# A change to a kernel

A Trainium2 kernel in Tile. Each change is traced through the code before it is run; then its result is given, and at the end why.

## The inputs

From the reference program:

~~~python
D_MODEL = 1024
BATCH = 1
SEQ = 256
DEPTH = 1
HEAD_DIM = 64
MIX_WIDTH = D_MODEL
RWKV_WIDTH = MIX_WIDTH // 2
MOBA_WIDTH = MIX_WIDTH - RWKV_WIDTH
RWKV_HEADS = RWKV_WIDTH // HEAD_DIM
MOBA_HEADS = MOBA_WIDTH // HEAD_DIM
DECAY_LORA = max(32, int(round(1.8 * D_MODEL ** 0.5 / 32)) * 32)
AAA_LORA = max(32, int(round(1.8 * D_MODEL ** 0.5 / 32)) * 32)
GATE_LORA = max(32, int(round(0.6 * D_MODEL ** 0.8 / 32)) * 32)
RWKV_LN_EPS = 64e-5
RWKV_PROJ = 3 * RWKV_WIDTH + DECAY_LORA + AAA_LORA + GATE_LORA
MOBA_PROJ = 3 * MOBA_WIDTH
IN_COLS = RWKV_PROJ + MOBA_PROJ
MOBA_BLOCK = 256
MOBA_TOPK = 3
MOBA_QUERY_CHUNK = 16
N_EXPERTS = 32
TOP_K = 4
D_FF = D_MODEL
SWIGLU_LIMIT = 7.0
SWIGLU_ALPHA = 1.702
EXPERT_ROWS = 128
NORM_EPS = 1e-6
N_MIXERS = 2
N_MEM = 256
MEM_HEADS = 4
MEM_HD = 64
SB_HEADS = 12
SB_HD = 64
SB_BLOCK = 128
HG_HEADS = 6
HG_DK = 128
HG_DV = 128
HG_CHUNK = 64
D_FF_2 = 4 * D_MODEL
D_MIX = SB_HEADS * SB_HD + MEM_HEADS * MEM_HD
LN_EPS = 1e-5
def setup_inputs(seed=0):
    out = dict(first_inputs(seed))
    for name, value in second_inputs(seed + 1).items():
        if name != "x":
            out[name + "_2"] = value
    return out
def setup_inputs(seed=0):
    import zlib
    import numpy as np
    out = dict(_drawn_inputs(seed))
    spreads = {}
    factors = {'norm1_g': 3.438,
     'rwkv_w_up': 8.0,
     'rwkv_k_k': 25.269,
     'rwkv_k_a': 3.539,
     'rwkv_ln_g': 18.589,
     'rwkv_ln_b': 45.591,
     'q_norm_g': 8.0,
     'k_norm_g': 8.0,
     'b_router': 30.878,
     'b_gate_up': 62.231,
     'b_down': 64.0,
     'ln_ffn_b_2': 2.782,
     'norm2_g': 4.894}
    for name, (base, spread) in spreads.items():
        noise = np.random.default_rng([zlib.crc32(name.encode()), seed]).standard_normal(out[name].shape)
        drawn = base * np.exp(spread * noise) if base else spread * noise
        out[name] = __import__('jax').numpy.asarray(drawn.astype(out[name].dtype))
    for name, factor in factors.items():
        out[name] = (out[name] * factor).astype(out[name].dtype)
    return out
~~~

## The kernel

This version passes the check below. Parts that the changes do not touch are left out, as marked.

~~~python
import math
from contextlib import ExitStack
import numpy as np
import concourse.bass as bass
import concourse.tile as tile
from concourse.bass import ds
from concourse import mybir
F32 = mybir.dt.float32
F32R = mybir.dt.float32r
BF16 = mybir.dt.bfloat16
I32 = mybir.dt.int32
AF = mybir.ActivationFunctionType
OP = mybir.AluOpType
AX = mybir.AxisListType
PSUM = bass.MemoryType.PSUM
T, D = 256, 1024
NE, CAP = 32, 64
# ... lines 18 to 23 stand in the diff
    n = 0
    for name, w in (("c", 8), ("g1", 8), ("g2", 8), ("mu", 15), ("w0", 4), ("a0", 4), ("kk", 4), ("ka", 4), ("rk", 4),
                    ("lng", 4), ("lnb", 4), ("g3", 8), ("b3", 8), ("qg", 1), ("kg", 1)):
        VC[name] = (n, w)
        n += w
    return n
NV = _cols()
CA = {}
CB = {}
def _consts():
# ... lines 34 to 37 left out
    a = [
        ("ident", p == f),
        ("ones", np.ones((128, 128))),
        ("lt", p < f),
        ("ngt", -1.0 * (p > f)),
        ("nones", -np.ones((128, 128))),
        ("neg", np.where(p < f, 0.0, -1e30)),
        ("iota", np.broadcast_to(f % 64, (128, 128))),
        ("sel32", p % 32 == np.arange(32)[None, :]),
# ... lines 47 to 50 left out
    b = [
# ... lines 52 to 57 left out
        ("blk16", same16),
        ("e16", p % 16 == np.arange(16)[None, :]),
# ... lines 60 to 64 left out
    for lst, col in ((a, CA), (b, CB)):
# ... lines 66 to 69 left out
        out.append(np.ascontiguousarray(np.concatenate([v.astype(np.float32) for _, v in lst], 1)))
# ... lines 71 to 74 left out
class InOrder:
    def __init__(self, tc, last=None):
        self.tc, self.last = tc, last
    def _keep(self, i):
        if self.last is not None:
# ... lines 80 to 84 left out
    def matmul(self, *a, **k):
        return self._keep(self.tc.nc.tensor.matmul(*a, **k))
    def transpose(self, *a, **k):
        return self._keep(self.tc.nc.tensor.transpose(*a, **k))
class Kernel:
    def __init__(self, tc, A, out):
        self.tc, self.nc, self.A, self.out = tc, tc.nc, A, out
        self.ne = NE
        self.es = ExitStack()
    def pool(self, name, bufs=1, side=None, es=None, **kw):
        return (es or self.es).enter_context(self.tc.tile_pool(name=name, bufs=bufs, side=side, **kw))
    def psum(self, name="ps", chain=False):
        return (self.ppr if chain else self.pps).tile([128, 512], F32, tag="ps", name=name)
    def stream(self, src, rows, cols, pool=None, pieces=1):
        t = (pool or self.ring).tile([128, 4096], F32, tag="w", name="w")
        v = t[:, :rows * cols].rearrange("p (k f) -> p k f", k=rows)
        n = rows // pieces
        for i in range(0, rows, n):
            self.last_dma = self.nc.sync.dma_start(v[:, i:i + n], src[:, i:i + n]).ins
        return v
    def split(self, pool, src, n, name, eng):
        hi = pool.tile([128, n], F32R, tag=name + "h", name=name + "h")
        lo = pool.tile([128, n], F32R, tag=name + "l", name=name + "l")
        self.nc.scalar.activation(hi, src, AF.Copy)
        eng.tensor_tensor(lo, src, hi.bitcast(F32), op=OP.subtract)
        return hi, lo
    def run(self):
        with self.es:
# ... lines 113 to 117 left out
            with ExitStack() as ep:
# ... lines 119 to 122 left out
                with self.tc.issue_after(self.last_chunk):
                    self.w3 = [self.stream(w_in[:, :, c * 512:(c + 1) * 512], 8, 512) for c in range(2)]
# ... lines 125 to 129 left out
    def setup(self):
# ... lines 131 to 146 left out
        self.gate2 = cp.tile([128, D], F32, tag="gate2", name="gate2")
# ... lines 148 to 153 left out
    def v(self, name, i=None):
        o, w = VC[name]
        return self.vec[:, o:o + w] if i is None else self.vec[:, o + i:o + i + 1]
    def k(self, name):
        o, w = CA[name]
        return self.ca[:, o:o + w]
# ... lines 160 to 164 left out
    def rsqrt(self, out, src, eps=None, scale=1.0, refine=None):
        ACT, DVE = self.nc.scalar, self.nc.vector
        w = out.shape[1]
        if eps is None:
            ACT.activation(out, src, AF.Ln, scale=scale)
        else:
            ACT.activation(out, src, AF.Ln, bias=self.eps(eps)[:out.shape[0]], scale=scale)
        ACT.activation(out, out, AF.Exp, scale=-0.5)
        if refine:
            m = refine.tile([128, 2, w], F32, tag=f"nwt{w}", name="nwt", bufs=2)
            DVE.tensor_scalar(m[:, 0], src, scale, eps, op0=OP.mult, op1=OP.add)
# ... lines 176 to 188 left out
    def expert_bias(self, pool):
        nc, A = self.nc, self.A
        ACT, DVE = nc.scalar, nc.vector
        DVE.tensor_copy(self.selb, self.k("sel32")[0:96])
# ... lines 193 to 195 left out
        for i in range(3):
            r = slice(32 * i, 32 * i + 32)
            ACT.activation(self.bgu[r], t[r], AF.Copy)
            if i < 2:
                DVE.tensor_tensor(t[32 * i + 32:32 * i + 64], t[r], self.bgu[r], op=OP.subtract)
    def phase1(self):
        nc, tc, A = self.nc, self.tc, self.A
        PE, ACT, DVE, POOL = nc.tensor, nc.scalar, nc.vector, nc.gpsimd
        ident, x1, xm, rs = self.k("ident"), self.x1, self.xm, self.rs
        right = lambda name, es, bufs=1: self.pool(name, bufs=bufs, side="right", es=es)
        e1s, e2s, e3s, eL, eA = (ExitStack() for _ in range(5))
        p1 = right("p1", e1s)
        for e in (1e-6, 64e-5, 1e-5):
            self.eps(e)
        scw = self.gate2[:, 0:512].rearrange("p (k m) -> p k m", k=8)
        POOL.memset(scw, 0.0)
        sg = p1.tile([128, 8], F32, tag="sg", name="sg")
# ... lines 213 to 224 stand in the diff
                w = self.stream(A["w_ada"][:, i * 512:(i + 1) * 512].rearrange("(k p) f -> p k f", p=128), 8, 512)
                for k in range(8):
                    j = k % 4
                    PE.matmul(ps[32 * j:32 * j + 32, :], scw[:, k, 32 - i:64 - i], w[:, k, :],
                              start=n == 0 and 0 < k < 4, stop=n == len(cis) - 1 and k >= 4, skip_group_check=True)
# ... lines 230 to 257 stand in the diff
            for j in range(4):
                PE.matmul(ps[:, 4 * j:4 * j + 4], r[:, cols(j)], self.k("sel32")[:, i0:i0 + 4], start=True,
                          stop=True, skip_group_check=True)
# ... lines 261 to 268 stand in the diff
        self.rsqrt(rs, ss, 1e-6, 1.0 / D, p1)
        for a in range(2):
            DVE.tensor_scalar(xn[:, a], x1[:, a], rs[:, a:a + 1], None, op0=OP.mult)
        xT = []
        for k in range(8):
            if k % 2 == 0:
                ps = self.psum("xt", chain=True)
# ... lines 276 to 278 left out
            xT.append(o)
        ic = lambda t: t.rearrange("p (i j) -> p i j", j=4)
        scale1, shift1 = (p1.tile([128, 8], F32, tag=n, name=n) for n in ("scale1", "shift1"))
# ... lines 282 to 286 left out
        big = lambda n: (pe2 if n in ("gv", "rT", "vT") else pe3).tile([128, 4, T], F32, tag=n, name=n)
        X, Y = lend(0), lend(1)
        eH = ExitStack()
        ph = right("ph", eH)
        hh = ph.tile([128, 8, T], F32R, tag="hh", name="hh")
        hl = ph.tile([128, 8, T], F32R, tag="hl", name="hl")
        for g in range(2):
            pv = ada_col(ra if g == 0 else ada_rows((1, 3)), 0)
# ... lines 295 to 297 left out
            for k in range(4 * g, 4 * g + 4):
                hf = pxn.tile([128, T], F32, tag="hf", name="hf", bufs=4)
                if k % 2:
                    ACT.activation(hf, xT[k], AF.Identity, scale=scale1[:, k:k + 1], bias=shift1[:, k:k + 1])
                else:
                    DVE.tensor_scalar(hf, xT[k], scale1[:, k:k + 1], shift1[:, k:k + 1], op0=OP.mult, op1=OP.add)
                ACT.activation(hh[:, k], hf, AF.Copy)
                (POOL if k % 2 else DVE).tensor_tensor(hl[:, k], hf, hh[:, k].bitcast(F32), op=OP.subtract)
# ... lines 306 to 311 left out
        def wsplit(pool, src, ncols):
            nsp[0] += 1
            return self.split(pool, src, ncols, "ws", POOL if nsp[0] % 4 == 0 else DVE)
        def dense_T(src, ncols, tiles, consume):
            w = self.stream(src, 8, ncols)
            banks = [self.psum("pj") for _ in range((len(tiles) + 1) // 2)]
            for k in range(8):
                wh, wl = wsplit(pws, w[:, k, :], ncols)
                for i, (c0, m) in enumerate(tiles):
                    o = banks[i // 2][:m, (i % 2) * 256:(i % 2) * 256 + 256]
                    PE.matmul(o, wh[:, c0:c0 + m], hh[:, k], start=k == 0 and i % 2 == 0, stop=False,
                              skip_group_check=True)
                    PE.matmul(o, wh[:, c0:c0 + m], hl[:, k], start=False, stop=False, skip_group_check=True)
                    PE.matmul(o, wl[:, c0:c0 + m], hh[:, k], start=False, stop=k == 7, skip_group_check=True)
            for i, (c0, m) in enumerate(tiles):
                consume(i, banks[i // 2][:m, (i % 2) * 256:(i % 2) * 256 + 256], m)
        def dense_N(src, consume, then=lambda: None):
            w = self.stream(src, 8, 512)
# ... lines 330 to 341 left out
        omu = p1.tile([128, 15], F32, tag="omu", name="omu")
        DVE.tensor_scalar(omu, self.v("mu"), -1.0, 1.0, op0=OP.mult, op1=OP.add)
        pms = [pa.tile([128, T + 1], F32, tag=f"pm{i}", name=f"pm{i}") for i in range(3)]
        for t in pms:
            POOL.memset(t[:, 0:1], 0.0)
        npm = [0]
        def shift_mix(dst, ps, m, mi):
            pm = pms[npm[0] % 3]
            npm[0] += 1
            ACT.activation(pm[:m, 1:T + 1], ps, AF.Copy, scale=self.v("mu", mi)[:m])
            DVE.scalar_tensor_tensor(dst, ps, omu[:m, mi:mi + 1], pm[:m, 0:T], op0=OP.mult, op1=OP.add)
        xwa = pa.tile([128, T], F32, tag="xwa", name="xwa")
        xg = pa.tile([80, 2, T], F32, tag="xg", name="xg")
# ... lines 355 to 365 left out
        for dst, rows, col in ((sig, slice(0, 64), "w0"), (av, slice(64, 128), "a0")):
            for h in range(2):
                ps = self.psum("lo", chain=True)
                for j in range(2):
                    m = 2 * h + j
                    PE.matmul(ps[:, j * 256:(j + 1) * 256], wua[rows, m * 128:(m + 1) * 128], xwa[rows], start=True,
                              stop=True)
                    ACT.activation(dst[:, m], ps[:, j * 256:(j + 1) * 256], AF.Sigmoid, bias=self.v(col, m))
        for h in range(2):
            ps = self.psum("g", chain=True)
# ... lines 376 to 380 left out
            ACT.activation(gv[:, 2 * h:2 * h + 2].rearrange("p a b -> p (a b)"), ps, AF.Copy)
        rT, kT, vT = big("rT"), X[:, 2], big("vT")
        four = [(128 * i, 128) for i in range(4)]
        for dst, c0, mi in ((kT, 512, 4), (rT, 0, 0), (vT, 1024, 8)):
            dense_T(w_in[:, :, c0:c0 + 512], 512, four,
                    lambda i, ps, m, dst=dst, mi=mi: shift_mix(dst[:, i], ps, m, mi + i))
# ... lines 387 to 391 left out
        aT, bT, ktT, rtT, prod = sig, av, kn, G, rT
        ge = p1.tile([128, 4, 4], F32, tag="ge", name="ge")
        oka = p1.tile([128, 4], F32, tag="oka", name="oka")
# ... lines 395 to 397 left out
        for g in ((0, 2), (2, 4)):
# ... lines 399 to 402 left out
            for j, m in enumerate(ms):
                ACT.activation(sq[:, j * 256:(j + 1) * 256], kT[:, m], AF.Square, scale=self.v("kk", m))
            ps = self.psum("n2", chain=True)
# ... lines 406 to 408 left out
            for j, m in enumerate(ms):
                DVE.scalar_tensor_tensor(kn[:, m], kT[:, m], self.v("kk", m), sq[:, j * 256:(j + 1) * 256],
                                         op0=OP.mult, op1=OP.mult)
            kf = tmp("kf")
            for j, m in enumerate(ms):
                ACT.activation(kf[:, j * 256:(j + 1) * 256], av[:, m], AF.Identity, scale=self.v("ka", m),
                               bias=oka[:, m:m + 1])
            DVE.tensor_tensor(fl(kT, g), fl(kT, g), kf, op=OP.mult)
            e1, e2, e3 = tmp("e1"), tmp("e2"), tmp("e3")
            ACT.activation(e1, fl(G, g), AF.Exp, scale=-DECAY_C)
            DVE.tensor_copy(ge[:, g[0]:g[1]], e1.rearrange("p (a c t) -> p a c t", a=2, c=4)[:, :, :, 63])
            ACT.activation(e2, fl(G, g), AF.Exp, scale=DECAY_C)
            POOL.tensor_tensor(e3, fl(G, g), fl(sig, g), op=OP.subtract)
            ACT.activation(e3, e3, AF.Exp, scale=-DECAY_C)
# ... lines 423 to 425 left out
            POOL.tensor_tensor(fl(ktT, g), fl(kT, g), e2, op=OP.mult)
            POOL.tensor_tensor(fl(rtT, g), fl(rT, g), e1, op=OP.mult)
        eL.close()
        eB, eC = ExitStack(), ExitStack()
        pb = self.pool("pb", es=eB)
        blk16, e16, idd = self.kb("blk16"), self.kb("e16"), self.kb("idd")
        v4 = lambda ap: ap.rearrange("p (h q) -> p h q", h=4)
        h8 = lambda t: t.rearrange("p (h d) -> p h d", h=8)
        bc = lambda m, n: self.kb(m)[:, None, :].to_broadcast([128, n, 128])
# ... lines 435 to 437 left out
        def pairs(lhs, rhs, tt, name):
            for p in range(2):
                r = slice(64 * p, 64 * p + 64)
                ps = self.psum(name, chain=True)
                for m in range(4):
                    PE.matmul(ps[:, m * 128:(m + 1) * 128], lhs[r, m, tt], rhs[r, m, tt], start=True, stop=True,
                              skip_group_check=True)
                yield p, v4(ps)
        def sub(s):
            tt = slice(s * 128, s * 128 + 128)
            L16 = pb.tile([128, 8, 128], F32, tag="L16", name="L16")
            Lof = pb.tile([128, 8, 128], F32, tag="Lof", name="Lof", bufs=2)
# ... lines 450 to 484 stand in the diff
        DVE.tensor_scalar(qg, self.v("qg"), 0.125, None, op0=OP.mult)
        pq = right("pq", eH)
        turn = []
        def qk_norm(dst, gain):
            def f(a, ps):
                qs = pq.tile([128, 512], F32, tag="mqs", name="mqs", bufs=2)
                ACT.activation(qs, ps, AF.Copy)
# ... lines 492 to 497 left out
                DVE.tensor_tensor(h8(qs), h8(qs), r2[:, :, None].to_broadcast([128, 8, 64]), op=OP.mult)
                turn.append((dst, gain, a, qs))
            return f
        def turned():
            for dst, gain, a, qs in turn:
                pt = self.psum("mt")
                for m in range(4):
                    PE.transpose(pt[:, m * 128:(m + 1) * 128], qs[:, m * 128:(m + 1) * 128], ident)
                ACT.activation(dst[:, :, a * 128:(a + 1) * 128], pt.rearrange("p (m t) -> p m t", m=4), AF.Copy,
                               scale=gain)
            turn.clear()
        dense_N(w_in[:, :, 1824:2336], qk_norm(qn, qg))
        dense_N(w_in[:, :, 2336:2848], qk_norm(kn2, self.v("kg")), turned)
# ... lines 511 to 517 stand in the diff
        with tc.issue_after(self.last_dma):
            for c in range(4):
                r = slice(256 * c, 256 * c + 256)
                nc.sync.dma_start(wr[:, 2 * c:2 * c + 2], A["w_router"][r].rearrange("(p k) e -> p k e", k=2))
                nc.sync.dma_start(sc2[:, 2 * c:2 * c + 2], A["norm2_g"][r].rearrange("(p k) -> p k", k=2))
            nc.sync.dma_start(cvec, A["b_router"].partition_broadcast(128))
        pv = ada_col(r1, 6, by_run)
        DVE.scalar_tensor_tensor(ic(sc2), pv[:, 2:4], 1.0, ic(sc2), op0=OP.add, op1=OP.mult)
        DVE.tensor_copy(ic(sh2), pv[:, 0:2])
        ps = self.psum("cv")
        for k in range(8):
            PE.matmul(ps[:, 0:NE], sh2[:, k:k + 1].to_broadcast([128, 128]), wr[:, k], start=k == 0, stop=k == 7)
# ... lines 530 to 536 stand in the diff
            tt = slice(s * 128, s * 128 + 128)
            nat = {}
            R = (Y[:, 3] if s else kT).rearrange("p m t -> p (m t)").rearrange("p (h a j) -> p h a j", h=8, a=2)
            for n, src in (("v", vT), ("a", aT), ("b", bT), ("k", ktT)):
                if n in ("b", "k"):
                    d = pb1.tile([128, 4, 128], F32, tag="dc", name="dc")
                    for m in range(4):
                        DVE.tensor_tensor(d[:, m].rearrange("p (c t) -> p c t", c=2),
                                          src[:, m, tt].rearrange("p (c t) -> p c t", c=2),
                                          ge[:, m, 2 * s:2 * s + 2, None].to_broadcast([128, 2, 64]), op=OP.mult)
                ps = self.psum("tr", chain=True)
                for m in range(4):
                    PE.transpose(ps[:, m * 128:(m + 1) * 128], d[:, m] if n in ("b", "k") else src[:, m, tt], ident)
                if n == "a":
                    ACT.activation(R[:, :, 0, :], h8(ps), AF.Copy)
                else:
                    t = pb1.tile([128, 512], F32, tag=f"n{n}", name=f"n{n}", bufs=2 if n == "b" else 1)
                    ACT.activation(t, ps, AF.Copy)
                    nat[n] = t
            Lak, Lrk = big4("Lak"), big4("Lrk")
            Lrb = (pb1 if s else pb).tile([128, 8, 128], F32, tag="Lrb" if s else "L16", name="Lrb")
            for dst, l, r, mk in ((Lak, ktT, aT, "mak"), (Lrk, ktT, rtT, "mrk"), (Lrb, bT, rtT, "mrk")):
                for p, ps in pairs(l, r, tt, "lk"):
                    DVE.tensor_tensor(par(dst, p), ps, bc(mk, 4), op=OP.mult)
            ps = self.psum("lv", chain=True)
            for h in range(8):
                PE.matmul(ps[:, h * 64:(h + 1) * 64], Lak[:, h], nat["v"][:, h * 64:(h + 1) * 64], start=True,
                          stop=True, skip_group_check=True)
            ACT.activation(R[:, :, 1, :], h8(ps), AF.Copy)
            ps = self.psum("yv", chain=True)
            for h in range(8):
                PE.matmul(ps[half(h), (h // 2) * 128:(h // 2) * 128 + 128], nat["v"][:, h * 64:(h + 1) * 64], Lrk[:, h],
                          start=True, stop=True, skip_group_check=True)
            ACT.activation(yr[:, :, tt], v4(ps), AF.Copy)
            for c in range(2):
                if 2 * s + c > 2:
                    break
                cr = slice(64 * c, 64 * c + 64)
                ps = self.psum("zk", chain=True)
                for h in range(8):
                    hc = slice(h * 64, (h + 1) * 64)
                    PE.matmul(ps[half(h), (h // 2) * 64:(h // 2) * 64 + 64], nat["k"][cr, hc], nat["v"][cr, hc],
                              start=True, stop=True, skip_group_check=True)
                z = zs[2 * s + c] = pb1.tile([128, 256], F32, tag=f"z{2 * s + c}", name="z")
# ... lines 581 to 594 stand in the diff
            for hf in range(2):
                for dst, l, r in ((Ft, Lof, D2), (Rp, D2, R2)):
                    ps = self.psum("f", chain=True)
                    for h in range(4):
                        PE.matmul(ps[:, h * 128:(h + 1) * 128], l[:, 4 * hf + h], r[:, 4 * hf + h], start=True,
                                  stop=True, skip_group_check=True)
                    ACT.activation(dst[:, 4 * hf:4 * hf + 4], v4(ps), AF.Copy)
            U = Rp
            for it in range(3):
                Un = big4("U")
                for hf in range(2):
                    hsl = slice(4 * hf, 4 * hf + 4)
                    ps = self.psum("u", chain=True)
                    for h in range(4):
                        PE.matmul(ps[:, h * 128:(h + 1) * 128], Ft[:, 4 * hf + h], U[:, 4 * hf + h], start=True,
                                  stop=True, skip_group_check=True)
                    DVE.tensor_tensor(Un[:, hsl], v4(ps), Rp[:, hsl], op=OP.add)
# ... lines 612 to 614 left out
        py, yq = {}, []
        for s in range(2):
            parts2[s] = sub2(s)
        for s in range(2):
            nb, R, Lrb = parts2[s]
            tt = slice(s * 128, s * 128 + 128)
            U = solve(s)
            for c in range(2):
# ... lines 623 to 626 left out
                pz = self.psum("z", chain=True)
                for h in range(8):
                    hc = slice(h * 64, (h + 1) * 64)
                    PE.matmul(pz[half(h), (h // 2) * 64:(h // 2) * 64 + 64], nb[cr, hc], U[cr, h, 64:128],
                              start=h < 2, stop=False, skip_group_check=True)
                    if ch:
                        PE.matmul(pz[half(h), 256 + (h // 2) * 64:256 + (h // 2) * 64 + 64], U[cr, h, 0:64], nb[cr, hc],
                                  start=False, stop=True, skip_group_check=True)
                z = zs[ch]
                DVE.tensor_tensor(z, z, pz[:, 0:256], op=OP.add)
                if ch:
                    M = pb1.tile([128, 4, 64], F32, tag=f"M{ch}", name="M")
                    dg = pb1.tile([128, 4, 64], F32, tag="dg", name="dg")
                    POOL.tensor_tensor(dg, idd[:, None, :].to_broadcast([128, 4, 64]),
                                       ge[:, :, ch:ch + 1].to_broadcast([128, 4, 64]), op=OP.mult)
                    DVE.tensor_tensor(M, v4(pz[:, 256:512]), dg, op=OP.add)
                    pst = self.psum("state", chain=True)
                    for h in range(8):
                        PE.matmul(pst[half(h), (h // 2) * 64:(h // 2) * 64 + 64], M[half(h), h // 2],
                                  S[half(h), (h // 2) * 64:(h // 2) * 64 + 64], start=True, stop=True,
                                  skip_group_check=True)
                    DVE.tensor_tensor(z, z, pst[:, 0:256], op=OP.add)
                S = z
                yq.append((ch + 1, S))
            ps = self.psum("rp", chain=True)
            for h in range(8):
                PE.matmul(ps[half(h), (h // 2) * 128:(h // 2) * 128 + 128], U[:, h, 0:64], Lrb[:, h], start=True,
                          stop=True, skip_group_check=True)
            DVE.tensor_tensor(rtT[:, :, tt], v4(ps), rtT[:, :, tt], op=OP.add)
            py[s] = self.psum("y", chain=True)
            for h in range(8):
                PE.matmul(py[s][half(h), (h // 2) * 128:(h // 2) * 128 + 128], U[:, h, 64:128], Lrb[:, h], start=h < 2,
                          stop=False, skip_group_check=True)
            while yq and yq[0][0] // 2 == s:
                n, S_ = yq.pop(0)
                for h in range(8):
                    o = (h // 2) * 128 + (n % 2) * 64
                    PE.matmul(py[s][half(h), o:o + 64], S_[half(h), (h // 2) * 64:(h // 2) * 64 + 64],
                              rtT[half(h), h // 2, n * 64:(n + 1) * 64], start=False, stop=True, skip_group_check=True)
# ... lines 666 to 670 left out
        def moba_soft(hd):
            hp, h = hd // 2, hd % 2
            sl = slice(64 * h, 64 * h + 64)
            sc = self.psum("sc")
            PE.matmul(sc[:, 0:128], qn[sl, hp, 0:128], kn2[sl, hp, 0:128], start=True, stop=True)
            PE.matmul(sc[:, 128:384], qn[sl, hp, 128:256], kn2[sl, hp, 0:256], start=True, stop=True)
            s = sm[hd] = pmb.tile([128, 384], F32, tag="s", name="s")
            DVE.scalar_tensor_tensor(s, dist, 2.0 ** -(hd + 1), sc[:, 0:384], op0=OP.mult, op1=OP.add)
            st = pmb.tile([128, 6], F32, tag="st", name="st")
            for a, f in enumerate(parts_):
# ... lines 681 to 683 left out
            for a, f in enumerate(parts_):
                DVE.tensor_scalar(s[:, f], s[:, f], st[:, 4 + a:5 + a], None, op0=OP.mult)
        def moba_out(hd):
# ... lines 687 to 694 left out
            ACT.activation(pT, pt_[:, 0:384], AF.Copy)
# ... lines 696 to 698 left out
            if h:
                ACT.activation(ym[:, hp], po.pop(hp)[:, 0:256], AF.Copy)
# ... lines 701 to 711 left out
        self.wos = [self.stream(A["w_out"][:, c * 512:(c + 1) * 512].rearrange("(k p) f -> p k f", p=128), 8, 512)
# ... lines 713 to 716 left out
        gate = pwo.tile([128, D], F32, tag="gate", name="gate", bufs=1)
        eN = ExitStack()
        pc = right("pc", eN)
        for s in range(2):
            tt = slice(s * 128, s * 128 + 128)
            y = yr[:, :, tt]
            ps = self.psum("mean", chain=True)
# ... lines 724 to 728 left out
            ps = self.psum("var", chain=True)
            PE.matmul(ps, BM, sq, start=True, stop=True)
            self.rsqrt(sq, ps, 64e-5)
            pb_ = self.psum("bon", chain=True)
            for m in range(4):
                PE.matmul(pb_[:, m * 128:(m + 1) * 128], PB, prod[:, m, tt], start=True, stop=True,
                          skip_group_check=True)
# ... lines 736 to 744 left out
        def w_out(ks):
            todo = []
            for k in ks:
                yh, yl = self.split(pwo, ym[:, k - 4] if k > 3 else yr[:, k], T, "yo", DVE)
                for c in range(2):
                    wh, wl = wsplit(pwo, self.wos[c][:, k, :], 512)
                    todo += [(a, c, k, yh, yl, wh, wl) for a in range(2)]
                if k == 2:
                    continue
                for a, c, k, yh, yl, wh, wl in sorted(todo, key=lambda t: t[:2] if k == 3 else 0):
                    tt = slice(a * 128, (a + 1) * 128)
                    PE.matmul(po[c][a], yh[:, tt], wh, start=k == 4, stop=False)
                    PE.matmul(po[c][a], yl[:, tt], wh, start=False, stop=False)
# ... lines 758 to 766 stand in the diff
        eR = ExitStack()
        self.prp = right("pr", eR)
        for a in range(2):
            for c in range(2):
                cs = slice(c * 512, (c + 1) * 512)
                t = self.prp.tile([128, 512], F32, tag="gx", name="gx", bufs=2)
                DVE.tensor_tensor(t, po[c][a], gate[:, cs], op=OP.mult)
# ... lines 774 to 776 left out
            self.rsqrt(rs[:, a:a + 1], ss[:, a:a + 1], 1e-6, 1.0 / D, p1)
# ... lines 778 to 780 left out
        for a in range(2):
            POOL.tensor_copy(x1[:, a], xm[:, a])
# ... lines 783 to 787 left out
    def choose(self, a, wrs, cvec):
        nc = self.nc
        PE, ACT, DVE = nc.tensor, nc.scalar, nc.vector
        x1, rs, ident, pr = self.xm, self.rs, self.k("ident"), self.prp
        x1T = pr.tile([128, 8, 128], F32, tag=f"x1T{a}", name="x1T")
        for k in range(0, 8, 4):
            ps = self.psum("x1t", chain=k > 3)
# ... lines 795 to 797 left out
            if k:
                ACT.activation(x1T[:, k:k + 4], o, AF.Copy)
# ... lines 800 to 802 left out
        ps = self.psum("lg")
# ... lines 804 to 814 left out
        DVE.tensor_tensor(mask, lg, zap, op=OP.not_equal)
        self.lgs = getattr(self, "lgs", []) + [(lg, ng)]
    def rank(self):
        nc, pr, mask, W, Rm = self.nc, self.prp, self.mask, self.W, self.Rm
        PE, ACT, DVE = nc.tensor, nc.scalar, nc.vector
        for a in range(2):
            ps = self.psum("rk")
            PE.matmul(ps[:, 0:NE], self.k("lt"), mask[:, a], start=True, stop=a == 0)
            if a:
                PE.matmul(ps[:, 0:NE], self.k("ones"), mask[:, 0], start=False, stop=True)
# ... lines 825 to 827 left out
        for a, (lg, ng) in enumerate(self.lgs):
# ... lines 829 to 832 left out
    def count(self, pool):
        nc = self.nc
        ps = self.psum("ct")
        for a in range(2):
            nc.tensor.matmul(ps[:, 0:NE], self.k("ones"), self.mask[:, a], start=a == 0, stop=a == 1)
# ... lines 838 to 840 left out
        self.most = nc.values_load(self.cmax[0:1, 0:1], min_val=0, max_val=T)
    def overflow(self):
        nc, tc, A, ident = self.nc, self.tc, self.A, self.k("ident")
        PE, ACT, DVE, POOL = nc.tensor, nc.scalar, nc.vector, nc.gpsimd
        x1, xm = self.x1, self.xm
        with tc.If(self.most > CAP):
            with tc.tile_pool(name="pof", bufs=1) as pool:
# ... lines 848 to 850 left out
                with tc.For_i(0, NE, 1) as e:
# ... lines 852 to 865 left out
                    def weights(name, rows, cols):
                        w = pool.tile([128, 512], F32, tag="w", name="wo", bufs=2)
                        nc.sync.dma_start(w, A[name][ds(e, 1), rows, cols].rearrange("e p f -> p (e f)"))
                        return w
                    for a in range(2):
                        DVE.tensor_scalar(act, xm[:, a], self.rs[:, a:a + 1], None, op0=OP.mult)
                        turned(True)
                        for i in range(2):
# ... lines 874 to 888 left out
                            ACT.activation(s, g, AF.Sigmoid, scale=1.702)
# ... lines 890 to 897 left out
                        for i in range(2):
                            hs = slice(i * 512, (i + 1) * 512)
                            y = pool.tile([128, 512], F32, tag="y", name="oyy")
                            DVE.scalar_tensor_tensor(y, py[i], we[:, a:a + 1], self.gate2[:, hs], op0=OP.mult,
# ... lines 902 to 907 left out
    def issue(self, upto):
        A = self.A
        while self.issued < min(upto, 6 * self.ne):
            i = self.issued
            e, j = divmod(i, 6)
            pool = self.slot(i, lambda p: e < self.ne - 1 or p is not self.ring)
            if j < 4:
                g = A["w_gate_up"][e][256 * j:256 * (j + 1)].rearrange("(p k) f -> p k f", k=2)
                w = self.stream(g, 2, 2048, pool)
            else:
                d = A["w_down"][e][512 * (j - 4):512 * (j - 3)].rearrange("(p k) f -> p k f", k=4)
                w = self.stream(d, 4, 1024, pool, 4 if i == 6 * self.ne - 1 else 1)
# ... lines 920 to 922 left out
    def experts(self):
        nc, A = self.nc, self.A
        PE, ACT, DVE, POOL = InOrder(self.tc), nc.scalar, nc.vector, nc.gpsimd
# ... lines 926 to 931 left out
        POOL.dma_start(bd, A["b_down"])
        def bias_down():
            wt = pool.tile([32, T], F32, tag="wt", name="wt", bufs=1)
# ... lines 935 to 937 left out
            ACT.activation(wt, ps[0:32, 0:T], AF.Copy)
            DVE.tensor_tensor(bd, bd, self.gate2[0:32], op=OP.mult)
# ... lines 940 to 945 left out
        def gather(e):
# ... lines 947 to 956 left out
            for kk in range(0, 8, 4):
                ps = self.psum("ga")
                for k in range(4):
                    for a in range(2):
                        PE.matmul(ps[:, k * 128:(k + 1) * 128], xm[:, a, by_run(kk + k)], s[:, a],
                                  start=a == 0, stop=a == 1, skip_group_check=True)
                for k in range(4):
# ... lines 964 to 967 left out
                    else:
                        ACT.activation(xe[:, kk + k], o, AF.Identity, scale=g, bias=b)
# ... lines 970 to 973 left out
            swt = pool.tile([128, T], F32, tag="swt", name="swt")
            ACT.activation(swt, ps[:, 0:T], AF.Copy)
# ... lines 976 to 979 left out
        def gate_up(e, ws):
            xe = st[e & ~1][0][:, :, 64 * (e & 1):64 * (e & 1) + 64]
            pg, pu = self.psum("pg"), self.psum("pu")
            for p, off in ((pg, 0), (pu, 1024)):
                for h in range(2):
                    c = off + 512 * h
                    PE.matmul(p[64 * h:64 * h + 64, :], self.selb[:, e:e + 1].to_broadcast([96, 64]),
# ... lines 987 to 994 left out
            for c in cuts(e):
                ACT.activation(cut(s, c), cut(pg, c), AF.Sigmoid, scale=1.702)
# ... lines 997 to 1000 left out
        def down(e, act, ws):
            at = pool.tile([128, 4, 2, 64], F32, tag="at", name="at")
            for c in cuts(e):
# ... lines 1004 to 1006 left out
                ACT.activation(at[:, c], ps[:, c.start * 128:c.stop * 128].rearrange("p (j h s) -> p j h s", h=2, s=64),
                               AF.Copy)
# ... lines 1009 to 1017 left out
            for h in range(2):
                hs = slice(h * 512, (h + 1) * 512)
                DVE.tensor_tensor(st[e & ~1][2][r, hs], py[64 * h:64 * h + 64], self.gate2[64 * h:64 * h + 64, hs],
# ... lines 1021 to 1048 left out
    def memory_streams(self):
        nc, A = self.nc, self.A
        at = 6 * (self.ne - ME + 3)
        for until in (1 << 20, at - 0.5):
            self.slot(until, lambda p: p is self.ring)
# ... lines 1054 to 1057 left out
        w = self.stream(A["w_mem_kv_2"].rearrange("(k p) f -> p k f", p=128), 8, 512)
        self.mem = mem, w
    def memory_kv(self, pool):
        nc, A, ident = self.nc, self.A, self.k("ident")
        PE, ACT, DVE, POOL = nc.tensor, nc.scalar, nc.vector, nc.gpsimd
        mem, w = self.mem
        pk, pv = self.psum("mk"), [self.psum("mv") for _ in range(2)]
        for k in range(8):
# ... lines 1066 to 1068 left out
            m2 = pool.tile([128, 2 * T], F32R, tag="mhl", name="mhl", bufs=1)
            mh, ml = m2[:, 0:T], m2[:, T:2 * T]
            ACT.activation(mh, ps[:, 0:T], AF.Copy)
            DVE.tensor_tensor(ml, ps[:, 0:T], mh.bitcast(F32), op=OP.subtract)
            w2 = pool.tile([128, 1024], F32R, tag="bd", name="wml", bufs=2)
            wh, wl = w2[:, 0:512], w2[:, 512:1024]
            ACT.activation(wh, w[:, k], AF.Copy)
            (POOL if k % 2 else DVE).tensor_tensor(wl, w[:, k], wh.bitcast(F32), op=OP.subtract)
            for m in range(2):
                o = pk[:, m * 256:(m + 1) * 256]
                ws = slice(m * 128, (m + 1) * 128)
                PE.matmul(o, wh[:, ws], mh, start=k == 0 and m == 0, stop=False, skip_group_check=True)
                PE.matmul(o, wh[:, ws], ml, start=False, stop=False, skip_group_check=True)
                PE.matmul(o, wl[:, ws], mh, start=False, stop=k == 7, skip_group_check=True)
# ... lines 1083 to 1087 left out
        ACT.activation(self.kmT, pk.rearrange("p (a b) -> p a b", a=2), AF.Copy)
        for a in range(2):
            ACT.activation(self.vmm[:, a], pv[a][:, 0:256], AF.Copy)
    def phase3(self):
        nc, tc, A, ident = self.nc, self.tc, self.A, self.k("ident")
        PE, ACT, DVE, POOL = nc.tensor, nc.scalar, nc.vector, nc.gpsimd
# ... lines 1094 to 1099 left out
        def wsplit(src, n=512):
            nsp[0] += 1
            return self.split(pw, src, n, "w3", POOL if nsp[0] < 9 or nsp[0] % 4 == 0 else DVE)
        def transposed(src, gain=None, bias=None):
            xh = pc.tile([128, 8, T], F32R, tag="xh", name="xh3")
            xl = pc.tile([128, 8, T], F32R, tag="xl", name="xl3")
            for k in range(0, 8, 2):
                ps = self.psum("x3t", chain=k % 4 > 0)
# ... lines 1108 to 1123 left out
                eng = POOL if gain is not None and k % 4 else DVE
# ... lines 1125 to 1145 left out
        kT = pa.tile([128, 6, T], F32, tag="kT", name="kT3")
# ... lines 1147 to 1248 left out
        def mem_soft(hd):
            hp, h = hd // 2, hd % 2
            sl = slice(64 * h, 64 * h + 64)
            sc = self.psum("ms")
# ... lines 1253 to 1401 left out
    A = {n: nc.dram_tensor(n, v.shape, mybir.dt.from_np(v.dtype), kind="ExternalInput").ap()
         for n, v in arrays.items()}
# ... lines 1404 to 1408 left out
~~~

## The check

Each version is built for the chip and then run in the instruction-level simulator with its race detector on. The run must end, and the outputs must be finite and agree with the reference within bounds. A version can fail by a data race, a semaphore race, a deadlock, NaN or inf, wrong values, a read of memory that it has not written, or a refusal by the build. The simulator fills memory that was never written with NaN and refuses most reads of bytes that still belong to an earlier tile. Tile gives a tile its slot at its first write; tiles of one tag take their slots in the order in which the code first writes them, while other ready work may be reordered; a deadlock over slots is found when the kernel is built.

## Change 1, to the kernel above

~~~diff
--- before.py
+++ after.py
@@ -18,6 +18,7 @@
 DECAY_C = math.exp(-0.5)
 BIG = 3.0e38
 SIG_MAX = 1.0 / (1.0 + math.exp(-1.702 * 7.0))
+SB = 15
 NP, B4, NZ, ME = 4, 5, 5, 12
 VC = {}
 def _cols():
@@ -213,12 +214,13 @@
         ACT.activation(sg, self.v("c"), AF.Sigmoid)
         DVE.tensor_tensor(scw[:, :, 32], sg, self.v("c"), op=OP.mult)
         bada = self.gate2[0:13, 512:1024]
+        POOL.memset(bada[0:1], 0.0)
         nc.sync.dma_start(bada[1:13], A["b_ada"])
         self.xs = ExitStack()
         lent = [self.pool(n, es=self.xs) for n in ("rx", "ry")]
         lend = lambda i: lent[i].tile([128, 4096], F32, tag="w", name="lent").rearrange("p (i m t) -> p i m t", i=4, m=4)
         pxn = self.pool("pxn", es=eL)
-        def ada_rows(cis):
+        def ada_rows(cis, tag="ar"):
             ps = self.psum("ada")
             PE.matmul(ps[0:32, :], ident[0:13, 1:33], bada, start=True, stop=False, skip_group_check=True)
             for n, i in enumerate(cis):
@@ -230,28 +232,12 @@
                 if i == 0:
                     nc.sync.dma_start(x1, A["x"].rearrange("(a p) d -> p a d", p=128))
                     self.expert_bias(pxn)
-            r = p1.tile([128, 512], F32, tag="ar", name="ar")
+            r = p1.tile([128, 512], F32, tag=tag, name="ar")
             ACT.activation(r, ps, AF.Copy)
             return r
-        gacc = p1.tile([128, 4, 512], F32, tag="gacc", name="gacc")
-        sc = scw[:, :, 32]
-        def gate_rows():
-            for q, i in enumerate((4, 5, 10, 11)):
-                w = self.stream(A["w_ada"][:, i * 512:(i + 1) * 512].rearrange("(k p) f -> p k f", p=128), 8, 512)
-                o, eng = gacc[:, q], POOL if q % 2 else DVE
-                for k in range(8):
-                    c = sc[:, k:k + 1]
-                    if eng is DVE and k:
-                        DVE.scalar_tensor_tensor(o, w[:, k], c, o, op0=OP.mult, op1=OP.add)
-                    else:
-                        eng.tensor_scalar(w[:, k] if k else o, w[:, k], c, None, op0=OP.mult)
-                        if k:
-                            eng.tensor_tensor(o, w[:, k], o, op=OP.add)
-                r = slice(32 * q, 32 * q + 1)
-                eng.tensor_tensor(o[r], o[r], self.gate2[r, 512:1024], op=OP.add)
-        def gate_bc(q):
+        def gate_bc(i):
             ps = self.psum("adab", chain=True)
-            PE.matmul(ps, self.k("ones"), gacc[:, q], start=True, stop=True)
+            PE.matmul(ps, self.k("sel32")[:, i:i + 1].to_broadcast([128, 128]), rg, start=True, stop=True)
             return ps
         def ada_col(r, i0, cols=lambda j: slice(j * 128, (j + 1) * 128)):
             ps = self.psum("adac")
@@ -261,8 +247,6 @@
             return ps[:, 0:16].rearrange("p (j i) -> p i j", i=4)
         xn = pxn.tile([128, 2, D], F32, tag="xn", name="xn")
         ss = p1.tile([128, 2], F32, tag="ss", name="ss")
-        for q, i in enumerate((4, 5, 10, 11)):
-            nc.gpsimd.dma_start(self.gate2[32 * q:32 * q + 1, 512:1024], A["b_ada"][i:i + 1])
         ra = ada_rows((0, 2))
         for a in range(2):
             ACT.activation(xn[:, a], x1[:, a], AF.Square, accum_out=ss[:, a:a + 1])
@@ -450,35 +434,33 @@
             for p, ps in pairs(aT, bT, tt, "lab"):
                 DVE.tensor_tensor(par(L16, p), ps, bc("m16", 4), op=OP.mult)
                 DVE.tensor_tensor(par(Lof, p), ps, bc("moff", 4), op=OP.mult)
-            Lc = pb.tile([128, 8, 16], F32, tag=f"Lc{s}", name="Lc")
             ps = self.psum("lc", chain=True)
             for h in range(8):
                 PE.matmul(ps[:, h * 16:(h + 1) * 16], L16[:, h], e16, start=True, stop=True, skip_group_check=True)
-            ACT.activation(Lc.rearrange("p h q -> p (h q)"), ps[:, 0:128], AF.Copy)
-            Tc = pb.tile([128, 8, 16], F32, tag=f"Tc{s}", name="Tc")
-            POOL.tensor_copy(Tc, e16[:, None, :].to_broadcast([128, 8, 16]))
-            return Lof, Lc, Tc
-        def invert(s, r):
-            Lof, Lc, Tc = parts[s]
-            if r % 4 == 0:
-                rows[s] = self.psum("row", chain=True)
-                for q in range(r, min(r + 4, 15)):
-                    if s == 0:
-                        sel[q] = pb.tile([128, 128], F32, tag="sel", name="sel", bufs=5)
-                        POOL.tensor_scalar(sel[q], blk16, e16[:, q:q + 1], None, op0=OP.mult)
-                    PE.matmul(rows[s][:, (q % 4) * 128:(q % 4) * 128 + 128], sel[q], Lc.rearrange("p h q -> p (h q)"),
-                              start=True, stop=True, skip_group_check=True)
+            ACT.activation(Lc[:, s].rearrange("p h q -> p (h q)"), ps[:, 0:128], AF.Copy)
+            return Lof
+        Lc, Tc = (pb.tile([128, 2, 8, 16], F32, tag=n, name=n) for n in ("Lc", "Tc"))
+        POOL.tensor_copy(Tc.rearrange("p s h q -> p (s h) q"), e16[:, None, :].to_broadcast([128, 16, 16]))
+        sel = []
+        for q in range(15):
+            sel.append(pb.tile([128, 128], F32, tag="sel", name="sel", bufs=SB))
+            POOL.tensor_scalar(sel[q], blk16, e16[:, q:q + 1], None, op0=OP.mult)
+        def invert(r):
+            if r % 2 == 0:
+                rows[0] = self.psum("row", chain=True)
+                for q in range(r, min(r + 2, 15)):
+                    PE.matmul(rows[0][:, (q % 2) * 256:(q % 2) * 256 + 256], sel[q],
+                              Lc.rearrange("p s h q -> p (s h q)"), start=True, stop=True, skip_group_check=True)
             n = 15 - r
-            t = pb.tile([128, 8, 16], F32, tag=f"tq{s}", name="tq")
-            o = (r % 4) * 128
-            DVE.tensor_tensor(t[:, :, 0:n], rows[s][:, o:o + 128].rearrange("p (h q) -> p h q", h=8)[:, :, r + 1:16],
-                              Tc[:, :, r:r + 1].to_broadcast([128, 8, n]), op=OP.mult)
-            DVE.tensor_tensor(Tc[:, :, r + 1:16], Tc[:, :, r + 1:16], t[:, :, 0:n], op=OP.add)
-        parts = [sub(s) for s in range(2)]
-        parts2, rows, sel = {}, {}, {}
+            t = pb.tile([128, 16, 16], F32, tag="tq", name="tq")
+            o = (r % 2) * 256
+            T = Tc.rearrange("p s h q -> p (s h) q")
+            DVE.tensor_tensor(t[:, :, 0:n], rows[0][:, o:o + 256].rearrange("p (h q) -> p h q", h=16)[:, :, r + 1:16],
+                              T[:, :, r:r + 1].to_broadcast([128, 16, n]), op=OP.mult)
+            DVE.tensor_tensor(T[:, :, r + 1:16], T[:, :, r + 1:16], t[:, :, 0:n], op=OP.add)
+        parts, parts2, rows = [sub(s) for s in range(2)], {}, {}
         for r in range(15):
-            for s in range(2):
-                invert(s, r)
+            invert(r)
         qn, kn2 = Y[:, 0], Y[:, 1]
         vm = Y[:, 2].rearrange("p m t -> p (m t)").rearrange("p (a f) -> p a f", a=2)
         qg = p1.tile([128, 1], F32, tag="qg", name="qg")
@@ -511,7 +493,7 @@
         dense_N(w_in[:, :, 2848:3360], lambda a, ps: ACT.activation(vm[:, a], ps, AF.Copy), turned)
         eH.close()
         r1 = ada_rows(range(6, 10))
-        gate_rows()
+        rg = ada_rows((4, 5, 10, 11), "ag")
         wr = p1.tile([128, 8, NE], F32, tag="wr", name="wr")
         cvec = self.W[:, 0]
         sc2, sh2 = self.sc2, self.sh2
@@ -530,7 +512,8 @@
         DVE.tensor_tensor(cvec, cvec, ps[:, 0:NE], op=OP.add)
         POOL.tensor_tensor(wr, wr, sc2[:, :, None].to_broadcast([128, 8, NE]), op=OP.mult)
         for m in range(4):
-            DVE.scalar_tensor_tensor(prod[:, m], rT[:, m], self.v("rk", m), kT[:, m], op0=OP.mult, op1=OP.mult)
+            ACT.activation(prod[:, m], rT[:, m], AF.Copy, scale=self.v("rk", m))
+        POOL.tensor_tensor(prod, prod, kT, op=OP.mult)
         pb1 = right("pb1", eC)
         big4 = lambda n: pb1.tile([128, 8, 128], F32, tag="b4", name=n, bufs=B4)
         def sub2(s):
@@ -581,14 +564,14 @@
                 ACT.activation(z, ps[:, 0:256], AF.Copy)
             return nat["b"], R, Lrb
         def solve(s):
-            Lof, Lc, Tc = parts[s]
+            Lof, Ts = parts[s], Tc[:, s]
             nb, R, Lrb = parts2[s]
             D2 = big4("Dt")
             Dt = D2.rearrange("p h (b q) -> p h b q", q=16)
             for hf in range(2):
                 hsl = slice(4 * hf, 4 * hf + 4)
                 (POOL if hf else DVE).tensor_tensor(
-                    Dt[:, hsl], Tc[:, hsl, None, :].to_broadcast([128, 4, 8, 16]),
+                    Dt[:, hsl], Ts[:, hsl, None, :].to_broadcast([128, 4, 8, 16]),
                     blk16.rearrange("p (b q) -> p b q", q=16)[:, None].to_broadcast([128, 4, 8, 16]), op=OP.mult)
             Ft, Rp = big4("Ft"), big4("Rp")
             R2 = R.rearrange("p h a j -> p h (a j)")
@@ -758,9 +741,9 @@
                     PE.matmul(po[c][a], yh[:, tt], wl, start=False, stop=k == 3)
                 todo = []
         w_out((4, 5, 6, 7))
-        for dst, q in ((gate, 0), (self.gate2, 2)):
+        for dst, i in ((gate, 4), (self.gate2, 10)):
             for h in range(2):
-                ACT.activation(dst[:, h * 512:(h + 1) * 512], gate_bc(q + h), AF.Copy)
+                ACT.activation(dst[:, h * 512:(h + 1) * 512], gate_bc(i + h), AF.Copy)
         eN.close()
         e2s.close()
         w_out((0, 1, 2, 3))
~~~

### Trace

1. Hunks in order.
- Constant `SB = 15`.
- `POOL.memset(bada[0:1], 0.0)` is added: `gate2` partition 0, columns 512:1024.
- `ada_rows` takes a `tag`. `gacc` (p1, 8192 B per partition) and `gate_rows` go. `gate_bc(i)` multiplies a broadcast `sel32` column by `rg`.
- The four gpsimd DMAs of `b_ada` rows into `gate2[32*q]` go.
- `sub` writes `Lc[:, s]` of one [128,2,8,16] tile. `Tc` is merged likewise, `sel` becomes 15 tiles with `bufs=SB`, and `invert(r)` serves both halves from one PSUM bank per two rows.
- `rg = ada_rows((4, 5, 10, 11), "ag")` replaces `gate_rows()`.
- `prod` is made by four ACT copies with scale, then one POOL multiply.
- `solve` reads `Ts = Tc[:, s]`; the gate loops call `gate_bc(4), (5), (10), (11)`.

2. Is partition 0 of `bada` still written before it is read? `PE.matmul(ps[0:32, :], ident[0:13, 1:33], bada, ...)` reads partitions 0 to 12. Row 0 of `ident[0:13, 1:33]` is all zero, but 0 times NaN would be NaN. The removed DMA for q=0 used to fill `gate2[0:1, 512:1024]`. The new memset fills the same bytes, and `nc.sync.dma_start(bada[1:13], A["b_ada"])` fills the other 12. The two writes touch disjoint partitions. Tile orders the matmul after both, so that read is covered. Partitions 32, 64 and 96 of these columns were read only in `gate_rows`, which is gone.

3. Does `ada_rows` work for chunks 10 and 11? The weight is `scw[:, k, 32 - i:64 - i]`. For i=4 it is 28:60, with column 32 at place 4; for i=11 it is 21:53, with column 32 at place 11. All lie inside 64, and every other column is zero from the memset. Output row 32j+i thus collects k=j and k=j+4. The bias matmul puts `b_ada[i]` on row i through partition i+1.
Start flags: quadrant 0 starts with the bias matmul, and quadrants 1 to 3 start at n=0, k=1..3. The Trainium skill's PSUM page says such a start clears bits over the bank within the written quadrants only, so quadrant 0's bias stays. All 128 rows and 512 columns are written before `ACT.activation(r, ps, AF.Copy)`.

4. Does `gate_bc` give the same gate? The lhsT is `sel32[:, i:i+1]` broadcast to [128,128], one where p%32 == i. The product on every output row is the sum over j of `rg[32j+i]`: bias once plus four partial sums. Rows of unrequested chunks are multiplied by zero and are finite (bias or zero). `sel32` has 32 columns and i is at most 11. `rg` is assigned before the closure is called, and p1 also held `gacc` up to the same calls.
Writing `self.gate2` with gates 10 and 11 overwrites `scw` and `bada`. `gate_bc` no longer needs either, and earlier readers are tracked by Tile.

5. Do the new streams or banks block? `gate_rows` streamed four `w` tiles from the ring in the order 4, 5, 10, 11; `ada_rows` streams the same four. They are freed by PE reads instead of DVE and POOL. One more `psum("ada")` tile is taken after r1's bank has its ACT copy queued; neither waits on a later instruction. `self.last_dma` still names the chunk 11 load, since no other stream follows it.

6. Are `Lc` and `Tc` defined and written in time? `sub` names `Lc`, bound in the enclosing function before `parts = [sub(s) for s in range(2)]`. Each `sub(s)` copies `ps[:, 0:128]` into 8x16 elements of `Lc[:, s]`, so s=0 and s=1 fill the tile. `Tc` gets `e16` over [128,16,16] on POOL. The local `T` in `invert` shadows the global only there, and it is assigned before its only uses. The global `T` of other closures is untouched.

7. The `invert` loop.
- r=0: a new bank; q=0 to columns 0:256, q=1 to 256:512, each a single matmul of 256 fp32 columns. The second start clears the first's bits, not its data, and nothing accumulates later in that bank. n=15, o=0; the PSUM slice [128,16,15] matches `T[:, :, 0:1]` broadcast.
- r=1: no new bank, o=256, n=14.
- r=7: o=256, n=8, read from the bank taken at r=6.
- r=14: a new bank, `range(14, 15)` writes only q=14 to 0:256, and o=0, n=1 reads only that.
Unwritten columns 256:512 of the last bank are never read. Flattened (s h q) is s*128+h*16+q in both `Lc` and the h=16 view, so the halves stay separate. The recurrence on `Tc` is the old one for 16 heads together.

8. Could a bank conflict arise inside that loop? DVE reads a bank after both matmuls into it have been issued, and the odd r issues no PE write there. The next even r uses a new tile. The language's bank-level dependency covers PE against DVE in the same bank. Each DVE instruction has one PSUM input.

9. `sel` slots and space. Fifteen tiles have fifteen slots, all written before the first `invert`, so none waits for a release. Growth is 10 x 512 = 5120 B in pb. `Lc`, `Tc` and `tq` stay at 1024 B per pair. p1 falls by 8192 and gains 2048, a drop of 6144 B. p1 is open whenever pb is, so the joint total falls by 1024 B. The grand total cannot be formed from the printed lines, but it does not grow.

10. `prod` is `rT` by the alias line `aT, bT, ktT, rtT, prod = sig, av, kn, G, rT`. ACT scales it in place with a [128,1] scale under `AF.Copy`, the form `shift_mix` also uses. POOL multiplies by `kT` in SBUF; both are [128,4,256]. `rtT` took its `rT` values earlier, in the loop before `eL.close()`. `kT` is overwritten as `R` in `sub2(0)`, traced later, so Tile makes that ACT write wait for POOL's read. The product order (r*rk)*k is kept.

11. `solve`: `Ts` is [128,8,16]; `Ts[:, hsl, None, :]` broadcasts to [128,4,8,16] as before. `parts[s]` is now `Lof` alone, with two slots for two values. Lines left out at the end of `solve` are not judged.

12. Weighing: no fault appears. The riskiest new access is the read of `bada` row 0 after its DMA was removed, closed by `POOL.memset(bada[0:1], 0.0)`. Next is the merged bank in `invert`, closed by the r=14 count. The forecast is that the check is met.

Verdict before the run: it passes the check (chance of passing: 90 in 100).

### Result

The version passed the check. It also gave the right result on a Trainium2 chip.

## Why change 1 passed

A near version read memory that it had not written, or went out of bounds:

~~~text
RuntimeError: Attempt to read data for sbuf tensor gate2_74 (id: 14) accessed memory that's partially uninitialized
~~~

From that version to this one:

~~~diff
--- before.py
+++ after.py
@@ -215,4 +215,5 @@
         DVE.tensor_tensor(scw[:, :, 32], sg, self.v("c"), op=OP.mult)
         bada = self.gate2[0:13, 512:1024]
+        POOL.memset(bada[0:1], 0.0)
         nc.sync.dma_start(bada[1:13], A["b_ada"])
         self.xs = ExitStack()
~~~

The change could most easily have broken at partition 0 of `bada`. `PE.matmul(ps[0:32, :], ident[0:13, 1:33], bada, ...)` reads partitions 0 to 12, but `nc.sync.dma_start(bada[1:13], A["b_ada"])` writes only 1 to 12. Before the change, partition 0 was filled by the q=0 trip of the removed loop, `nc.gpsimd.dma_start(self.gate2[32 * q:32 * q + 1, 512:1024], ...)`. That loop was meant for `gate_rows`, yet it also covered this row.

Now `POOL.memset(bada[0:1], 0.0)` writes the same 512 columns. The near version differs by that line alone, and its run stopped on a read of `gate2_74` that was "partially uninitialized". The message does not name the reading instruction; the bias matmul is the likely one.

The deciding rule, from the check and the message, is that every byte an operand of a plain matmul covers must be written before it is read. The zero row `ident[0, 1:33]` does not excuse the read.

The rest holds as printed: the `sel32` column, which is one on the four partitions with p%32 == i, sums the four partial rows plus one bias. Each two-row bank in `invert` is read only in columns written for it, r=14 included.

The trace in hindsight. The forecast was right, and step 2 decided it: it found that the removed q=0 DMA had been filling partition 0 and that the memset replaces it.

One step is false. Step 8 says "Each DVE instruction has one PSUM input"; in `invert` the multiply has one, while the add of `t` into `T` has none, both inputs being in SBUF. The conclusion on conflicts is unaffected. Step 4's "no longer needs either" is loosely worded: the old `gate_bc` read `gacc` and `ones`, and never `scw` or `bada`.

Step 9's "p1 is open whenever pb is" rests partly on left-out lines, since no closing of `eB` or `e1s` is printed. Its byte counts recompute: 5120 up in pb, 6144 down in p1, 1024 less together. The pass settles that the space fits, and that the end of `solve`, left unjudged in step 11, works with the merged tiles.

To carry over. When a change removes a write whose stated purpose has gone, list every other operand that covers those bytes, including rows that a matmul multiplies by zero, and find which line now writes them first.
